# A change to a kernel

A Trainium2 kernel in Tile. Each change is traced through the code before it is run; then its result is given, and at the end why.

## The inputs

From the reference program:

~~~python
D_MODEL = 1024
BATCH = 1
SEQ = 256
DEPTH = 2
MEM_LEN = 256
D_FF = 2816
CONV_D = D_MODEL
CONV_K = 31
N_HEADS = 8
HEAD_DIM = 64
V_DIM = 2 * HEAD_DIM
QK_D = N_HEADS * 2 * HEAD_DIM
ATTN_D = N_HEADS * V_DIM
Q_BLOCK = 128
N_BUCKETS = 32
MAX_DISTANCE = 128
POOL_WINDOWS = (2, 4, 8, 16)
POOL_GROUPS = len(POOL_WINDOWS)
POOL_D = D_MODEL
POOL_GD = POOL_D // POOL_GROUPS
X_HEADS = 4
X_HEAD_DIM = D_MODEL // X_HEADS
X_D = X_HEADS * X_HEAD_DIM
N_BRANCH = 3
SPLITS = (2 * CONV_D,
          2 * CONV_D + QK_D,
          2 * CONV_D + 2 * QK_D,
          2 * CONV_D + 2 * QK_D + ATTN_D,
          2 * CONV_D + 2 * QK_D + ATTN_D + POOL_D)
IN_COLS = SPLITS[-1] + N_BRANCH * D_MODEL
RMS_EPS = 1e-6
LN_EPS = 1e-5
NEG_INF = -1e30
kernel_name = "hybrid_conv_diffattn_pool_macaron_trunk"
_drawn_inputs = setup_inputs
def setup_inputs(seed: int = 0) -> dict:
    key = jax.random.key(seed)
    ks = jax.random.split(key, 24)
    f32 = jnp.float32
    def nrm(k, shape, scale):
        return jax.random.normal(k, shape, f32) * scale
    L = DEPTH
    return {
        "x": nrm(ks[0], (BATCH, SEQ, D_MODEL), 1.0),
        "mem": nrm(ks[1], (BATCH, MEM_LEN, D_MODEL), 1.0),
        "norm_g": 1.0 + nrm(ks[2], (L, 8, D_MODEL), 0.05),
        "ffn_w1": nrm(ks[3], (L, 2, D_MODEL, D_FF), D_MODEL ** -0.5),
        "ffn_w3": nrm(ks[4], (L, 2, D_MODEL, D_FF), D_MODEL ** -0.5),
        "ffn_w2": nrm(ks[5], (L, 2, D_FF, D_MODEL), D_FF ** -0.5),
        "w_in": nrm(ks[6], (L, D_MODEL, IN_COLS), D_MODEL ** -0.5),
        "conv_dw": nrm(ks[7], (L, CONV_K, CONV_D), CONV_K ** -0.5),
        "conv_dw_b": nrm(ks[8], (L, CONV_D), 0.02),
        "conv_ln_g": 1.0 + nrm(ks[9], (L, CONV_D), 0.05),
        "conv_ln_b": nrm(ks[10], (L, CONV_D), 0.02),
        "conv_pw": nrm(ks[11], (L, CONV_D, D_MODEL), CONV_D ** -0.5),
        "attn_lam": nrm(ks[12], (L, 4, HEAD_DIM), 0.1),
        "attn_subln": 1.0 + nrm(ks[13], (L, V_DIM), 0.05),
        "attn_o": nrm(ks[14], (L, ATTN_D, D_MODEL), ATTN_D ** -0.5),
        "rel_bias": nrm(ks[15], (N_BUCKETS, N_HEADS), 0.5),
        "pool_w": nrm(ks[16], (L, POOL_GROUPS, POOL_GD, POOL_GD), POOL_GD ** -0.5),
        "pool_scale": 1.0 + nrm(ks[17], (L, POOL_D), 0.1),
        "pool_o": nrm(ks[18], (L, POOL_D, D_MODEL), POOL_D ** -0.5),
        "w_out": nrm(ks[19], (L, D_MODEL, D_MODEL), D_MODEL ** -0.5),
        "mem_norm": 1.0 + nrm(ks[20], (L, D_MODEL), 0.05),
        "xattn_q": nrm(ks[21], (L, D_MODEL, X_D), D_MODEL ** -0.5),
        "xattn_kv": nrm(ks[22], (L, D_MODEL, 2 * X_D), D_MODEL ** -0.5),
        "xattn_o": nrm(ks[23], (L, X_D, D_MODEL), X_D ** -0.5),
    }
def setup_inputs(seed=0):
    import zlib
    import numpy as np
    out = dict(_drawn_inputs(seed))
    spreads = {}
    factors = {'conv_dw_b': 2.911, 'conv_ln_b': 6.554, 'attn_lam': 3.0}
    for name, (base, spread) in spreads.items():
        noise = np.random.default_rng([zlib.crc32(name.encode()), seed]).standard_normal(out[name].shape)
        drawn = base * np.exp(spread * noise) if base else spread * noise
        out[name] = __import__('jax').numpy.asarray(drawn.astype(out[name].dtype))
    for name, factor in factors.items():
        out[name] = (out[name] * factor).astype(out[name].dtype)
    return out
~~~

## The kernel

This version passes the check below. Parts that the changes do not touch are left out, as marked.

~~~python
import bisect
import math
from collections import deque
from contextlib import ExitStack
import concourse.bass as bass
import concourse.tile as tile
from concourse import mybir
from concourse._compat import with_exitstack
from concourse.masks import make_identity
F32 = mybir.dt.float32
F32R = mybir.dt.float32r
AF = mybir.ActivationFunctionType
ALU = mybir.AluOpType
AX = mybir.AxisListType
TABLE = {AF.Silu: 0, AF.Tanh: 1, AF.Exp: 1}
P = 128
D = 1024
T = 256
NB = D // P
NPAIR = NB // 2
DFF = 2816
LAYERS = 2
# ... lines 23 to 25 left out
BUCKETS = 32
# ... lines 27 to 31 left out
CW = 256
PART_KB = 4
PE_KB = 0.65
LO_KB = 0.28
PART_BUFS = 5
STAGE_BUFS = 6
# ... lines 38 to 53 left out
def bucket_ranges():
    import numpy as np
    n = np.arange(T, dtype=np.float32)
    half = BUCKETS // 2
# ... lines 58 to 70 left out
    ps, pn = dims[0]
# ... lines 72 to 98 left out
class Plan:
# ... lines 100 to 107 left out
    def tile(self, pool, tag, bufs, shape, dt):
        t = pool.tile(list(shape), dt, name=tag, tag=tag, bufs=bufs)
        self.tag[t.tensor.name] = tag
        self.bufs[tag] = bufs
        return t
    def begin(self):
        self.open = []
    def close(self):
        self.open = None
    def add(self, queue, fn, args, kw):
# ... lines 118 to 182 left out
    def price(self, op, q, fn, outs, ins, args, kw):
# ... lines 184 to 206 left out
        if q == "ACT":
            op.func = kw.get("func")
            return (51.0 if psum else 93.0) + 0.833 * n + 93.0 * min(scal, 1) + (93.0 if "accum_out" in kw else 0.0)
# ... lines 210 to 212 left out
    def order(self):
        ops = self.ops
        for o in ops:
            for d in o.deps:
                ops[d].succ.append(o)
# ... lines 218 to 225 left out
        users, first = {}, {}
        for o in ops:
            for t in o.tiles:
                users[t] = users.get(t, 0) + 1
                first[t] = min(first.get(t, math.inf), o.due)
        waiting = {}
        for t, k in first.items():
            waiting.setdefault(self.tag[t], []).append((k, t))
# ... lines 234 to 236 left out
        got, last = set(), {}
# ... lines 238 to 245 left out
        done = []
# ... lines 247 to 265 left out
        while len(done) < len(ops):
            best = None
            for q in self.NAMES:
                f = free[q]
                pick = None
                for j, (_, i) in enumerate(avail[q]):
# ... lines 272 to 286 left out
            if best is None:
                raise RuntimeError("no instruction can go on: %d of %d" % (len(done), len(ops)))
# ... lines 289 to 297 left out
            end = t + cost
            if o.dma:
                hw = max(hw, t) + 450.0
                ring = max(ring, hw + 650.0) + o.dma / 360.0
                end = ring
            o.end = end
            for b in o.banks:
                e = bank.get(b)
                bank[b] = (max(end, e[0]) if e and e[1] == q else end, q)
            for x in o.tiles:
                g = self.tag[x]
                if x not in got:
                    got.add(x)
                    slots[g].pop(0)
                    for k, (_, y) in enumerate(waiting[g]):
# ... lines 313 to 316 left out
                last[x] = max(last.get(x, 0.0), end + CROSS_LAT)
                if not users[x]:
                    bisect.insort(slots[g], last[x])
            for s in o.succ:
                s.ready = max(s.ready, end + s.deps[o.i])
# ... lines 322 to 326 left out
            done.append(o)
        done.sort(key=lambda o: (o.start, o.i))
        return done
    def emit(self, tc):
        done = self.order()
        E = mybir.EngineType
        with tc.manual_schedule(engines={E.PE, E.DVE, E.Activation, E.Pool, E.SP}):
            for o in done:
# ... lines 335 to 337 left out
    def __init__(self, chunks, fn, dve=0.0):
        self.chunks, self.fn, self.dve = chunks, fn, dve
class Trunk:
    def __init__(self, ctx, tc, ins, out):
# ... lines 342 to 345 left out
        self.wp = pool("wp", 3)
        self.act = pool("act", ACT_BUFS)
        self.tmpp = pool("tmp", TMP_BUFS)
# ... lines 349 to 358 left out
    def t2k(self, dt=F32):
        return self.nc.tile(self.act, "t2k", ACT_BUFS, [P, 2, T], dt)
    def tmp(self, dt=F32):
        return self.nc.tile(self.tmpp, "tmp", TMP_BUFS, [P, 2, T], dt)
    def held(self):
        return self.nc.tile(self.heldp, "held", HELD_BUFS, [P, 2, T], F32)
    def mm_ps(self):
        return self.nc.tile(self.mmp, "mm", MM_BANKS, [P, 2, T], F32)
    def at_ps(self, shape=(P, 2, T)):
        return self.nc.tile(self.atp, "at", AT_BANKS, shape, F32)
    def tiny(self, shape, bufs=12):
        return self.nc.tile(self.small, "tiny" + "x".join(map(str, shape[1:])), bufs, shape, F32)
    def spawn(self, gen, urgent=True):
        self.resume((gen, 0.0))
    def resume(self, job):
        gen, late = job
        outer = self.nc.now
        while True:
# ... lines 377 to 383 left out
            elif not wait():
                self.idle.append((wait, (gen, 0.0)))
                break
        self.nc.now = outer
    def poll(self):
        again = True
        while again:
            again = False
            for i, (cond, job) in enumerate(self.idle):
                if cond():
                    del self.idle[i]
                    self.resume(job)
                    again = True
                    break
    def tick(self, dt):
        self.now += dt
        self.nc.now = self.now
        self.poll()
    def need(self, cond):
        self.poll()
        assert cond()
    def load_parts(self, spec, kbs):
        nc = self.nc
# ... lines 407 to 430 stand in the diff
        ptr, used = 0, 0
        for i, s in enumerate(self.steps):
            used += len(s.chunks)
            while ptr < len(flat) and ptr < used + AHEAD:
                loaded.setdefault(flat[ptr][0], []).append(self.load_parts(flat[ptr][1], 2 if ptr < 2 else PART_KB))
                ptr += 1
            s.fn(loaded.pop(i, []))
            kbs = sum(c[1] for c in s.chunks)
            self.room = min(self.room, 2.0) + kbs * (PE_KB - LO_KB) - s.dve
            while self.bg and self.room > 0:
                cost, fn = self.bg.popleft()
                fn()
                self.room -= cost
    def step(self, chunks, fn, dve=0.0):
        self.steps.append(Step(chunks, fn, dve))
    def later(self, cost, fn):
        self.bg.append((cost, fn))
    def flush(self):
        while self.bg:
            self.bg.popleft()[1]()
    @staticmethod
# ... lines 452 to 496 stand in the diff
        nc = self.nc
        hi, lo = self.t2k(F32R), self.t2k(F32R)
        nc.scalar.copy(hi, src)
        nc.vector.tensor_tensor(lo, src, hi.bitcast(F32), ALU.subtract)
        return hi, lo
    def split_scaled(self, src, cols, hi=None, lo=None, blocks=(0, 1)):
        nc = self.nc
        if hi is None:
            hi, lo = self.t2k(F32R), self.t2k(F32R)
        for m in blocks:
            nc.scalar.activation(out=hi[:, m, :], in_=src[:, m, :], func=AF.Copy, scale=cols[m])
            nc.vector.scalar_tensor_tensor(out=lo[:, m, :], in0=src[:, m, :], scalar=cols[m],
                                           in1=hi[:, m, :].bitcast(F32), op0=ALU.mult, op1=ALU.subtract)
        return hi, lo
    def col_sums(self, ps, src_blocks, ones, first, last):
        nc = self.nc
        n = len(src_blocks)
        for i, b in enumerate(src_blocks):
            for t in range(2):
                nc.tensor.matmul(ps[:, t:t + 1], lhsT=b[:, t * P:(t + 1) * P], rhs=ones,
                                 start=(first and i == 0 and t == 0), stop=(last and i == n - 1),
                                 skip_group_check=True)
    def inv_sqrt(self, src):
# ... lines 520 to 531 stand in the diff
    @staticmethod
    def both(b):
        return b.unsqueeze(1).broadcast_to([P, 2, T])
    def sum_add(self, st, sq, direct=1):
        nc = self.nc
        st["n"] = st.get("n", 0) + 1
        if st["n"] > NPAIR - direct:
            st.setdefault("last", []).append(sq)
            return
        if st["n"] == 1:
            st["acc"] = sq
        elif st["n"] == 2:
            a = self.held()
            nc.gpsimd.tensor_tensor(a, st["acc"], sq, ALU.add)
            st["acc"] = a
        else:
            nc.gpsimd.tensor_tensor(st["acc"], st["acc"], sq, ALU.add)
        if st["n"] == NPAIR - direct:
            nc.gpsimd.tensor_tensor(st["acc"][:, 0, :], st["acc"][:, 0, :], st["acc"][:, 1, :], ALU.add)
    def stat_add(self, st, src, direct=1):
        keep = st.get("n", 0) >= NPAIR - direct
        sq = self.held() if keep else self.tmp()
        self.nc.scalar.activation(out=sq, in_=src, func=AF.Square)
        self.sum_add(st, sq, direct)
    def stat_close(self, st, ones):
        ps = self.at_ps((P, 2))
        blocks = [st["acc"][:, 0, :]] if "acc" in st else []
        for sq in st.get("last", []):
            blocks += [sq[:, 0, :], sq[:, 1, :]]
        self.col_sums(ps, blocks, ones, True, True)
        return ps
    def y_done(self, S, p, ps):
# ... lines 564 to 581 stand in the diff
    def post_norm(self, S, ones, eps, g, after_pair):
        nc = self.nc
        for n in ("xs", "rb"):
            S.pop(n, None)
        yield -URGE
        ps = self.stat_close(S["st"], ones)
        var = self.tiny([P, 2])
        if eps is None:
            nc.vector.tensor_tensor(var, ps, S["veps"], ALU.add)
# ... lines 591 to 597 stand in the diff
            if p:
                nc.vector.tensor_tensor(t, y, self.both(rb), ALU.mult)
            for m in range(2):
                if p == 0:
                    nc.vector.tensor_tensor(t[:, m, :], y[:, m, :], rb, ALU.mult)
                nc.vector.scalar_tensor_tensor(out=self.x[p][:, m, :], in0=t[:, m, :], scalar=g[2 * p + m],
                                               in1=self.x[p][:, m, :], op0=ALU.mult, op1=ALU.add)
            after_pair(p)
            nc.now += PAIR_KEY
    def mean_square(self, st, eps):
        v = self.tiny([P, 2])
        self.nc.vector.tensor_scalar(v, self.stat_close(st, self.ones_mean), eps, None, op0=ALU.add)
        return v
    def into_deferred(self, S, l, n_post, n_pre, ones, eps):
        N = {"xs": []}
        st = {}
        g = self.gcols(*n_pre)
        def after(p):
            N["xs"].append(self.split_scaled(self.x[p], g[2 * p:2 * p + 2]))
            self.nc.now += URGE
            self.stat_add(st, self.x[p], 0)
            self.nc.now -= URGE
        yield from self.post_norm(S, ones, eps, self.gcols(l, n_post), after)
        S.clear()
        S.update(N)
        yield URGE
        v = self.mean_square(st, EPS)
        r = self.inv_sqrt(v)
        S["xvar"] = v
        S["rb"] = self.spread(r)
    def into_normed(self, S, l, n_post, n_pre, ones, eps):
        nc = self.nc
        N = {"xs": []}
        st = {}
        g = self.gcols(*n_pre)
        yield from self.post_norm(S, ones, eps, self.gcols(l, n_post), lambda p: self.stat_add(st, self.x[p]))
        r = self.inv_sqrt(self.mean_square(st, EPS))
        rb = self.spread(r)
        for p in range(NPAIR):
            t = self.tmp()
            nc.vector.tensor_tensor(t, self.x[p], self.both(rb), ALU.mult)
            N["xs"].append(self.split_scaled(t, g[2 * p:2 * p + 2]))
# ... lines 640 to 642 left out
    def gcols(self, l, n):
        return [self.ng[:, (l * 8 + n) * NB + b:(l * 8 + n) * NB + b + 1] for b in range(NB)]
    def ffn(self, l, i, S, finish, last=False, at_down=()):
        nc = self.nc
        w1, w3, w2 = self.a["ffn_w1"][l, i], self.a["ffn_w3"][l, i], self.a["ffn_w2"][l, i]
        G = []
        def evac(p1, p3):
            a, s, g = self.tmp(), self.tmp(), self.tmp()
            nc.vector.tensor_tensor(a, p1, self.both(S["rb"]), ALU.mult)
            nc.scalar.activation(out=s, in_=a, func=AF.Silu)
            nc.vector.tensor_tensor(g, p3, s, ALU.mult)
            G.append(self.split_pair(g))
        def waiting(p1, p3):
            yield lambda: "rb" in S
            evac(p1, p3)
        def up(j):
            def fn(ch):
                self.need(lambda: "xs" in S)
                if j >= 2:
                    self.need(lambda: "rb" in S)
                if j == 3 and last:
                    self.rows_prepare(l, S)
                p1, p3 = self.mm_ps(), self.mm_ps()
                rhs = self.rhs_of(S["xs"])
                self.mm_fm([(p1, ch[0], rhs, True, True), (p3, ch[1], rhs, True, True)])
                self.spawn(waiting(p1, p3))
            return fn
        for j in range(DFF // CW):
            self.step([self.chunk(w1, j * CW), self.chunk(w3, j * CW)], up(j), 1.9)
        def down(p, q, ks):
            def fn(ch):
                if p == 0 and q == 0:
                    v4 = self.tiny([P, 2])
                    nc.vector.tensor_scalar(v4, S["xvar"], 4.0 * EPS, None, op0=ALU.mult)
                    S["veps"] = v4
                if p == 1 and q == 0:
                    for f in at_down:
                        f()
# ... lines 681 to 700 stand in the diff
            for q, (k0, n) in enumerate(ks):
                self.step([self.chunk(w2, p * CW, k0, n)], down(p, q, ks))
    def mem_split(self, l, M):
        def fn(_=None):
            M["xs"] = []
            g = [self.pcol("mem_norm", l, b) for b in range(NB)]
            for p in range(NPAIR):
                t = self.tmp()
# ... lines 709 to 723 stand in the diff
            self.mm_tm(ps, ch[0], self.rhs_of(M["xs"]))
            v = self.t2k()
            self.nc.scalar.copy(v, ps)
            M["v"][p] = v
        return [self.chunk(self.a["xattn_kv"][l], D + p * CW)], fn
    def conv_ops(self, l, C, p):
        nc = self.nc
        tap = lambda b, k: self.taps[:, (l * CONV_K + k) * NB + b:(l * CONV_K + k) * NB + b + 1]
        z = C["z"][p]
        def first():
            acc = self.t2k()
            C["acc"][p] = acc
            for m in range(2):
                b = 2 * p + m
                nc.vector.tensor_scalar(acc[:, m, :], z[:, m, :], tap(b, CONV_K - 1),
                                        self.pcol("conv_dw_b", l, b), op0=ALU.mult, op1=ALU.add)
        def direct(s):
            def fn():
                acc = C["acc"][p]
                for m in range(2):
                    nc.vector.scalar_tensor_tensor(out=acc[:, m, s:], in0=z[:, m, :T - s],
                                                   scalar=tap(2 * p + m, CONV_K - 1 - s),
                                                   in1=acc[:, m, s:], op0=ALU.mult, op1=ALU.add)
            return fn
        def product(s):
            def fn():
                acc, pr = C["acc"][p], self.tmp()
# ... lines 751 to 753 left out
                nc.vector.tensor_tensor(acc[:, :, s:], acc[:, :, s:], pr[:, :, :T - s], ALU.add)
            return fn
        self.later(0.55, first)
# ... lines 757 to 761 left out
        last = p == NPAIR - 1
        def done():
            self.sum_add(C["sum"], C["acc"][p], 0)
            if last:
                self.spawn(self.conv_norm(l, C))
        self.later(0.0, done)
    def conv_norm(self, l, C):
        nc = self.nc
        yield 2.5
        mu = self.tiny([P, 2])
        nc.vector.tensor_copy(mu, self.stat_close(C["sum"], self.ones_mean))
        yield 1.0
        mb = self.spread(mu)
        st = {}
        for p in range(NPAIR):
            nc.vector.tensor_tensor(C["acc"][p], C["acc"][p], self.both(mb), ALU.subtract)
            self.stat_add(st, C["acc"][p], 0)
        yield 4.5
        r = self.inv_sqrt(self.mean_square(st, LN_EPS))
        yield 1.6
        rb = self.spread(r)
        for p in range(NPAIR):
            t = C["acc"][p]
            nc.vector.tensor_tensor(t, t, self.both(rb), ALU.mult)
            v, th = self.tmp(), self.tmp()
# ... lines 787 to 791 left out
            nc.vector.scalar_tensor_tensor(out=t, in0=th, scalar=1.0, in1=v, op0=ALU.add, op1=ALU.mult)
            hi, lo = self.t2k(F32R), self.t2k(F32R)
            nc.scalar.activation(out=hi, in_=t, func=AF.Copy, scale=0.5)
            nc.vector.scalar_tensor_tensor(out=lo, in0=t, scalar=0.5, in1=hi.bitcast(F32),
                                           op0=ALU.mult, op1=ALU.subtract)
            C["xs"].append((hi, lo))
    def mixer(self, l, S, finish, fill_mid, split_mem):
# ... lines 799 to 802 left out
        C, Q = {"z": [], "acc": [None] * NPAIR, "sum": {}, "xs": []}, {"q": [], "k": [], "v": []}
        PL, G = {"in": [], "xs": []}, {"t": {}, "m": [None] * NPAIR}
        o_conv, o_q, o_k, o_v, o_pool, o_gate = 0, 2 * D, 3 * D, 4 * D, 5 * D, 6 * D
        def fm(c0, use, dve=0.0, w=w_in, src=S):
            def fn(ch):
                self.need(lambda: len(src.get("xs", ())) == NPAIR)
                ps = self.mm_ps()
                self.mm_fm([(ps, ch[0], self.rhs_of(src["xs"]), True, True)])
                use(ps)
            self.step([self.chunk(w, c0)], fn, dve)
        def use_gt(ps):
            C["th"] = self.tmp()
            nc.scalar.activation(out=C["th"], in_=ps, func=AF.Tanh, scale=0.5)
        def use_a(p):
            def fn(ps):
                z = self.t2k()
                nc.vector.scalar_tensor_tensor(out=z, in0=C["th"], scalar=1.0, in1=ps, op0=ALU.add, op1=ALU.mult)
                C["z"].append(z)
                self.conv_ops(l, C, p)
            return fn
        for p in range(NPAIR):
            fm(o_conv + D + p * CW, use_gt)
            fm(o_conv + p * CW, use_a(p), 0.6)
        for f in fill_mid:
            self.step(*f)
        def pooling(g, u):
            w, e = WINDOWS[g], WINDOWS[g] - 1
            cur, s = u, 1
            while s < w:
                nxt = self.tmp() if 2 * s < w else self.held()
                nc.gpsimd.tensor_copy(nxt[:, :, :s], cur[:, :, :s])
                nc.gpsimd.tensor_tensor(nxt[:, :, s:], cur[:, :, s:], cur[:, :, :T - s], ALU.add)
                cur, s = nxt, 2 * s
            yield 2.0 + 2.5 * (g + 1)
            pooled = self.tmp()
            nc.vector.scalar_tensor_tensor(out=pooled, in0=cur, scalar=1.0 / w, in1=u, op0=ALU.mult, op1=ALU.subtract)
            head = self.tiny([P, 2, 16], bufs=2)
            nc.vector.tensor_tensor(head[:, :, :e], cur[:, :, :e],
                                    self.inv_cnt[:, :e].unsqueeze(1).broadcast_to([P, 2, e]), ALU.mult)
            nc.vector.tensor_tensor(pooled[:, :, :e], head[:, :, :e], u[:, :, :e], ALU.subtract)
            PL["in"].append(self.split_pair(pooled))
        def use_u(g):
            def fn(ps):
                u = self.t2k()
                nc.scalar.copy(u, ps)
                self.spawn(pooling(g, u), False)
            return fn
        for g in range(4):
            fm(o_pool + g * CW, use_u(g), 1.4)
        def grouped(g, ch):
            ps = self.mm_ps()
            self.mm_fm([(ps, ch, self.rhs_of(PL["in"], 2 * g, 2), True, True)])
            PL["xs"].append(self.split_scaled(ps, [self.pcol("pool_scale", l, 2 * g + m) for m in range(2)]))
        def keep(name):
            def fn(ps):
                t = self.t2k()
                nc.scalar.copy(t, ps)
                Q[name].append(t)
            return fn
        for p in range(NPAIR):
            fm(o_q + p * CW, keep("q"))
            fm(o_k + p * CW, keep("k"))
        def v_step(p):
            def fn(ch):
                self.need(lambda: len(PL["in"]) > p)
                grouped(p, ch[1])
                ps = self.mm_ps()
                self.mm_tm(ps, ch[0], self.rhs_of(S["xs"]))
                keep("v")(ps)
            return fn
        for p in range(NPAIR):
            self.step([self.chunk(w_in, o_v + p * CW), self.chunk(a["pool_w"][l, p], 0, 0, 2)], v_step(p), 0.8)
        H = {}
        def head(h):
# ... lines 877 to 879 left out
            for mp in range(2):
                r = slice(64 * mp, 64 * mp + 64)
                nc.tensor.matmul(sc[mp][:, :T], lhsT=q[r, m, P:], rhs=k[r, m, :], start=True, stop=True,
                                 skip_group_check=True)
                nc.tensor.matmul(sc[mp][:, T:], lhsT=q[r, m, :P], rhs=k[r, m, :P], start=False, stop=True,
                                 skip_group_check=True)
            nm, sm, rc, rl = (self.tiny([P, 4]) for _ in range(4))
            Ls = [self.tmp().rearrange("p a b -> p (a b)") for _ in range(2)]
            parts = (slice(0, T), slice(T, T + P))
            for mp in range(2):
                L = Ls[mp]
                for i, r in enumerate(parts):
                    c = slice(2 * i + mp, 2 * i + mp + 1)
                    n = r.stop - r.start
                    nc.vector.scalar_tensor_tensor(out=L[:, r], in0=sc[mp][:, r], scalar=0.125,
                                                   in1=self.bias[:, h, T - n:], op0=ALU.mult, op1=ALU.add)
                    nc.vector.tensor_reduce(out=nm[:, c], in_=L[:, r], axis=AX.X, op=ALU.max, negate=True)
                    nc.scalar.activation(out=L[:, r], in_=L[:, r], func=AF.Exp, bias=nm[:, c], accum_out=sm[:, c])
            nc.vector.reciprocal(rc, sm)
            nc.vector.tensor_scalar(rl, rc, self.nlam[:, l:l + 1], None, op0=ALU.mult)
            pr = self.held().rearrange("p a b -> p (a b)")
            for i, r in enumerate(parts):
                nc.vector.tensor_scalar(pr[:, r], Ls[0][:, r], rc[:, 2 * i:2 * i + 1], None, op0=ALU.mult)
                nc.vector.scalar_tensor_tensor(out=pr[:, r], in0=Ls[1][:, r], scalar=rl[:, 2 * i + 1:2 * i + 2],
                                               in1=pr[:, r], op0=ALU.mult, op1=ALU.add)
            yield 9.0
# ... lines 906 to 910 left out
            nc.scalar.copy(pts[:, 0, :], pt[:, 0, :])
            nc.scalar.copy(pts[:, 1, :P], pt[:, 1, :P])
            yield 2.5
            o = self.at_ps((P, 2, P))
            v, c = Q["v"][h // 2], (h % 2) * P
            nc.tensor.matmul(o[:, 0, :], lhsT=pts[:, 0, :P], rhs=v[:, 0, c:c + P], start=True, stop=True,
                             skip_group_check=True)
            nc.tensor.matmul(o[:, 1, :], lhsT=pts[:, 0, P:], rhs=v[:, 0, c:c + P], start=False, stop=False,
                             skip_group_check=True)
            nc.tensor.matmul(o[:, 1, :], lhsT=pts[:, 1, :P], rhs=v[:, 1, c:c + P], start=False, stop=True,
                             skip_group_check=True)
            ss, var = self.tiny([P, 2]), self.tiny([P, 2])
            sq, on = self.tmp(), self.held()
            for t in range(2):
                nc.scalar.activation(out=sq[:, t, :P], in_=o[:, t, :], func=AF.Square, accum_out=ss[:, t:t + 1])
# ... lines 926 to 935 left out
            xs = H["xs"]
# ... lines 937 to 952 left out
        def branch(b, p, w, src, order, dve=0.6):
# ... lines 954 to 981 left out
        def wout(p):
            def fn(ch):
                ps = self.mm_ps()
                last = p == NPAIR - 1
# ... lines 986 to 997 left out
    def cross(self, l, S, M, fill, finish):
        nc = self.nc
        a = self.a
        X = {"q": [], "xs": []}
# ... lines 1002 to 1009 left out
        def head(h, qps):
            yield lambda: "rb" in S
            q = self.held()
            nc.vector.tensor_tensor(q, qps, self.both(S["rb"]), ALU.mult)
# ... lines 1014 to 1024 left out
            for t in range(2):
                nc.scalar.activation(out=e[:, t, :], in_=s[:, t, :], func=AF.Exp, bias=nb[:, t:t + 1], scale=0.0625,
                                     accum_out=sm[:, t:t + 1])
# ... lines 1028 to 1051 left out
        def o_step(p):
            def fn(ch):
                self.need(lambda: len(X["xs"]) == NPAIR)
                ps = self.mm_ps()
                last = p == NPAIR - 1
                if last:
                    self.y_done(S, p, ps)
                self.mm_fm([(ps, ch[0], self.rhs_of(X["xs"]), True, True)], last, self.y_last(S, ps) if last else None)
                if last:
                    self.spawn(finish())
                else:
                    self.y_done(S, p, ps)
            return fn
        for p in range(NPAIR):
            self.step([self.chunk(a["xattn_o"][l], p * CW)], o_step(p))
    def pcol(self, name, l, b):
        i = self.prow[name] + l * NB + b
        return self.pc[:, i:i + 1]
    def transposed(self, src, rows, dst):
        nc = self.nc
        ps = self.at_ps((P, P))
        nc.tensor.transpose(out=ps[:, :rows], in_=src[:rows, :], identity=self.ident[:rows, :rows])
        nc.vector.tensor_copy(dst, ps[:, :rows])
    def prologue(self):
# ... lines 1076 to 1079 left out
        def rows_in(eng, src):
            tiles = [[self.t2k().rearrange("p a b -> p (a b)") for _ in range(2)] for _ in range(2)]
            for h in range(2):
                for t in range(2):
                    eng.dma_start(out=tiles[t][h], in_=src[t * P:(t + 1) * P, h * 512:(h + 1) * 512])
# ... lines 1085 to 1092 left out
        self.mhalf = c.tile([P, 4], F32, name="mhalf")
        nc.gpsimd.memset(self.mhalf, -0.5)
        self.ones_mean = c.tile([P, 1], F32, name="ones_mean")
        nc.gpsimd.memset(self.ones_mean, 1.0 / D)
        self.ones_mean4 = c.tile([P, 1], F32, name="ones_mean4")
        nc.gpsimd.memset(self.ones_mean4, 4.0 / D)
# ... lines 1099 to 1101 left out
        self.x = [c.tile([P, 2, T], F32, name="x%d" % p) for p in range(NPAIR)]
# ... lines 1103 to 1110 left out
        def row_var(rows):
            s4 = self.tiny([P, 2, 2], bufs=2)
            for t in range(2):
                for h in range(2):
                    sq = self.tmp().rearrange("p a b -> p (a b)")
                    nc.scalar.activation(out=sq, in_=rows[t][h], func=AF.Square, accum_out=s4[:, t, h:h + 1])
            ss, v = self.tiny([P, 2]), self.tiny([P, 2])
            nc.vector.tensor_tensor(ss, s4[:, :, 0], s4[:, :, 1], ALU.add)
            nc.vector.tensor_scalar(v, ss, 1.0 / D, EPS, op0=ALU.mult, op1=ALU.add)
            return v
        S = self.S
        S["xs"] = []
# ... lines 1123 to 1126 left out
        for p in range(NPAIR):
            nc.now = START_KEY + PAIR_KEY * p
            to_fm(xin, p, self.x[p])
            S["xs"].append(self.split_scaled(self.x[p], g[2 * p:2 * p + 2]))
        nc.now = 0.0
        def stats():
            yield 5.5
            S["xvar"] = row_var(xin)
            r = self.inv_sqrt(S["xvar"])
            yield 6.0
            S["rb"] = self.spread(r)
# ... lines 1138 to 1140 left out
    def prologue_params(self):
# ... lines 1142 to 1144 left out
        self.prow = {n: i * LAYERS * NB for i, n in enumerate(names)}
        rows = len(names) * LAYERS * NB + LAYERS
        pr = c.tile([P, P], F32, name="pr")
        for n in names:
            q.dma_start(out=pr[self.prow[n]:self.prow[n] + LAYERS * NB, :],
# ... lines 1150 to 1153 left out
        ndw = LAYERS * CONV_K * NB
# ... lines 1155 to 1160 left out
        yield 20.0
# ... lines 1162 to 1166 left out
        nc.vector.tensor_scalar(self.taps, self.taps, 0.5, None, op0=ALU.mult)
        self.subln = c.tile([P, LAYERS], F32, name="subln")
        for l in range(LAYERS):
            li = 0.8 - 0.6 * math.exp(-0.3 * l)
            nc.vector.tensor_scalar(self.subln[:, l:l + 1], self.pc[:, rows - LAYERS + l:rows - LAYERS + l + 1],
                                    1.0 - li, None, op0=ALU.mult)
        self.lam_in, self.rb_in = lam_in, rb_in
    def prologue_attention(self):
# ... lines 1175 to 1179 left out
        for l in range(LAYERS):
            for i in range(2):
                nc.vector.tensor_tensor(prod[:, 2 * l + i, :], lv[:, l, 2 * i, :], lv[:, l, 2 * i + 1, :], ALU.mult)
        ls = c.tile([1, LAYERS * 2], F32, name="lam_sum")
        nc.vector.tensor_reduce(out=ls, in_=prod, axis=AX.X, op=ALU.add)
# ... lines 1185 to 1187 left out
        for l in range(LAYERS):
            li = 0.8 - 0.6 * math.exp(-0.3 * l)
            nc.vector.scalar_tensor_tensor(out=nl[:, l:l + 1], in0=le[:, 2 * l + 1:2 * l + 2], scalar=-li,
                                           in1=le[:, 2 * l:2 * l + 1], op0=ALU.add, op1=ALU.subtract)
        one_row = c.tile([1, P], F32, name="one_row")
        nc.gpsimd.memset(one_row, 1.0)
        yield 12.0
        ps = self.at_ps((P, LAYERS))
        nc.tensor.matmul(ps, lhsT=one_row, rhs=nl, start=True, stop=True)
# ... lines 1197 to 1201 left out
        for b, lo, hi in bucket_ranges():
            nc.gpsimd.tensor_copy(bv[:, T - hi:T - lo], rb_in[:, b:b + 1].broadcast_to([HEADS, hi - lo]))
# ... lines 1204 to 1213 left out
        yield 20.0
# ... lines 1215 to 1220 left out
    def prologue_memory(self):
        nc, a = self.nc, self.a
        q = nc.gpsimd
        self.mem_dram = self.dram.tile([NPAIR, P, 2, T], F32, name="mem_dram")
        mrows = self.rows_in(q, a["mem"][0])
        r = self.inv_sqrt(self.row_var(mrows))
        for t in range(2):
            for h in range(2):
                nc.vector.tensor_scalar(mrows[t][h], mrows[t][h], r[:, t:t + 1], None, op0=ALU.mult)
        yield 20.0
        for p in range(NPAIR):
            m = self.held()
            yield 2.0
            self.to_fm(mrows, p, m)
            q.dma_start(out=self.mem_dram[p], in_=m)
    def rows_prepare(self, l, S):
        nc = self.nc
        S["gb"] = [self.t2k() for _ in range(2)]
        g = self.a["norm_g"][l, 7]
        for i in range(2):
            nc.sync.dma_start(out=S["gb"][i].rearrange("p a b -> p (a b)"),
                              in_=g[i * 2 * T:(i + 1) * 2 * T].partition_broadcast(P))
        S["xt"], S["yg"] = [], []
        S["ss"] = self.tiny([P, 2, NPAIR], bufs=1)
        def turn(p):
            def fn():
                ps = self.at_ps()
                for t in range(2):
                    for m in range(2):
                        nc.tensor.transpose(out=ps[:, t, m * P:(m + 1) * P], in_=self.x[p][:, m, t * P:(t + 1) * P],
                                            identity=self.ident)
                o = self.t2k()
                nc.scalar.copy(o, ps)
                S["xt"].append(o)
# ... lines 1255 to 1282 stand in the diff
        self.prologue()
        self.run()
        self.nc.emit(self.tc)
    def layers(self):
        S = self.S
        M = [{"k": {}, "v": {}} for _ in range(LAYERS)]
        k = lambda l, *ps: [self.mem_k(l, M[l], p) for p in ps]
        v = lambda l, *ps: [self.mem_v(l, M[l], p) for p in ps]
        split = lambda l: ([], self.mem_split(l, M[l]))
        def setup():
            yield 8.0
            self.spawn(self.prologue_params(), False)
            yield 25.0
            self.spawn(self.prologue_attention(), False)
# ... lines 1297 to 1305 stand in the diff
                     at_down=[split(0)[1]] if l == 0 else [])
            for f in at_norm[l]:
                self.step(*f)
            self.mixer(l, S, lambda l=l: self.into_deferred(S, l, 3, (l, 4), self.ones_mean, 4.0 * EPS), in_mixer[l], split(l))
            for f in before_q[l]:
                self.step(*f)
# ... lines 1312 to 1324 stand in the diff
_INS = ["x", "mem", "norm_g", "ffn_w1", "ffn_w3", "ffn_w2", "w_in", "conv_dw", "conv_dw_b", "conv_ln_g", "conv_ln_b",
        "conv_pw", "attn_lam", "attn_subln", "attn_o", "rel_bias", "pool_w", "pool_scale", "pool_o", "w_out",
        "mem_norm", "xattn_q", "xattn_kv", "xattn_o"]
def kernel(**inputs):
    import numpy as np
    import concourse.bacc as bacc
    from concourse.bass_utils import run_bass_kernel_spmd
    nc = bacc.Bacc("TRN2", target_bir_lowering=False, num_devices=1)
    arrays, ins = {}, {}
    for name in _INS:
        v = np.ascontiguousarray(inputs[name])
        arrays["in_%s_dram" % name] = v
        ins[name] = nc.dram_tensor("in_%s_dram" % name, v.shape, mybir.dt.from_np(v.dtype), kind="ExternalInput").ap()
    out = nc.dram_tensor("out_0_dram", (1, T, D), F32, kind="ExternalOutput").ap()
    with tile.TileContext(nc) as tc:
        trunk_kernel(tc, ins, out)
    r = run_bass_kernel_spmd(nc, [arrays], core_ids=[0])
    return r.results[0]["out_0_dram"]
~~~

## The check

Each version is built for the chip and then run in the instruction-level simulator with its race detector on. The run must end, and the outputs must be finite and agree with the reference within bounds. A version can fail by a data race, a semaphore race, a deadlock, NaN or inf, wrong values, a read of memory that it has not written, or a refusal by the build. The simulator fills memory that was never written with NaN and refuses most reads of bytes that still belong to an earlier tile. Tile gives a tile its slot at its first write; tiles of one tag take their slots in the order in which the code first writes them, while other ready work may be reordered; a deadlock over slots is found when the kernel is built.

## Change 1, to the kernel above

~~~diff
--- before.py
+++ after.py
@@ -407,24 +407,27 @@
         nc.free_key = True
         src, nk = spec
         stages = []
+        cols = src.shape[2]
+        kbs = kbs * CW // cols
+        view = lambda t, n: t.rearrange("p k c -> p (k c)").rearrange("p (k c) -> p k c", c=cols)[:, :n, :]
         for k0 in range(0, nk, kbs):
             n = min(kbs, nk - k0)
-            st = nc.tile(self.wp, "wst", STAGE_BUFS, [P, PART_KB, CW], F32)
-            nc.sync.dma_start(out=st[:, :n, :], in_=src[:, k0:k0 + n, :])
-            stages.append(st[:, :n, :])
+            st = view(nc.tile(self.wp, "wst", STAGE_BUFS, [P, PART_KB, CW], F32), n)
+            nc.sync.dma_start(out=st, in_=src[:, k0:k0 + n, :])
+            stages.append(st)
         out = []
         for w in stages:
             n = w.shape[1]
-            hi = nc.tile(self.wp, "whi", PART_BUFS, [P, PART_KB, CW], F32R)
-            lo = nc.tile(self.wp, "wlo", PART_BUFS, [P, PART_KB, CW], F32R)
-            nc.scalar.copy(hi[:, :n, :], w)
-            nc.vector.tensor_tensor(lo[:, :n, :], w, hi[:, :n, :].bitcast(F32), ALU.subtract)
+            hi = view(nc.tile(self.wp, "whi", PART_BUFS, [P, PART_KB, CW], F32R), n)
+            lo = view(nc.tile(self.wp, "wlo", PART_BUFS, [P, PART_KB, CW], F32R), n)
+            nc.scalar.copy(hi, w)
+            nc.vector.tensor_tensor(lo, w, hi.bitcast(F32), ALU.subtract)
             out += [(hi[:, i, :], lo[:, i, :]) for i in range(n)]
         nc.free_key = False
         return out
     @staticmethod
-    def chunk(w, c0, k0=0, nk=NB):
-        return (w[k0 * P:(k0 + nk) * P, c0:c0 + CW].rearrange("(kb p) c -> p kb c", p=P), nk)
+    def chunk(w, c0, k0=0, nk=NB, cols=CW):
+        return (w[k0 * P:(k0 + nk) * P, c0:c0 + cols].rearrange("(kb p) c -> p kb c", p=P), nk)
     def run(self):
         flat = [(i, c) for i, s in enumerate(self.steps) for c in s.chunks]
         loaded = {}
@@ -452,45 +455,48 @@
     def half(xs, kb):
         hi, lo = xs[kb // 2]
         return hi[:, kb % 2, :], lo[:, kb % 2, :]
-    def mm_fm(self, jobs, by_block=False, after_block=None):
+    def mm_fm(self, jobs, by_block=False, after_block=None, blocks=(0, 1)):
         nc = self.nc
         nk = max(len(j[1]) for j in jobs)
         if by_block:
-            order = [(m, kb, j) for j in jobs for m in range(2) for kb in range(nk)]
+            order = [(m, kb, j) for j in jobs for m in blocks for kb in range(nk)]
         else:
-            order = [(m, kb, j) for kb in range(nk) for j in jobs for m in range(2)]
+            order = [(m, kb, j) for kb in range(nk) for j in jobs for m in blocks]
         for m, kb, (ps, chunk, rhs, first, last) in order:
             n = len(chunk)
             if kb >= n:
                 continue
             xh, xl = rhs[kb]
-            wh, wl = (w[:, m * P:(m + 1) * P] for w in chunk[kb])
+            wh, wl = (w[:, (m - blocks[0]) * P:(m - blocks[0] + 1) * P] for w in chunk[kb])
             self.tick(PE_KB / 2)
             nc.begin()
             for j, (l, r) in enumerate(((wh, xh), (wh, xl), (wl, xh))):
                 nc.tensor.matmul(ps[:, m, :], lhsT=l, rhs=r,
-                                 start=(first and kb == 0 and m == 0 and j == 0),
+                                 start=(first and kb == 0 and m == blocks[0] and j == 0),
                                  stop=(last and kb == n - 1 and j == 2),
                                  skip_group_check=True)
             nc.close()
             if after_block and last and kb == n - 1:
                 after_block(m)
-    def mm_tm(self, ps, chunk, rhs, first=True, last=True):
+    def mm_tm(self, ps, chunk, rhs, first=True, last=True, by_block=False, after_block=None):
         nc = self.nc
         n = len(chunk)
-        for kb in range(n):
+        order = [(t, kb) for t in range(2) for kb in range(n)] if by_block else \
+            [(t, kb) for kb in range(n) for t in range(2)]
+        for t, kb in order:
             xh, xl = rhs[kb]
             whi, wlo = chunk[kb]
-            for t in range(2):
-                self.tick(PE_KB / 2)
-                nc.begin()
-                s = slice(t * P, (t + 1) * P)
-                for j, (l, r) in enumerate(((xh, whi), (xl, whi), (xh, wlo))):
-                    nc.tensor.matmul(ps[:, t, :], lhsT=l[:, s], rhs=r,
-                                     start=(first and kb == 0 and t == 0 and j == 0),
-                                     stop=(last and kb == n - 1 and j == 2),
-                                     skip_group_check=True)
-                nc.close()
+            s = slice(t * P, (t + 1) * P)
+            self.tick(PE_KB / 2)
+            nc.begin()
+            for j, (l, r) in enumerate(((xh, whi), (xl, whi), (xh, wlo))):
+                nc.tensor.matmul(ps[:, t, :], lhsT=l[:, s], rhs=r,
+                                 start=(first and kb == 0 and t == 0 and j == 0),
+                                 stop=(last and kb == n - 1 and j == 2),
+                                 skip_group_check=True)
+            nc.close()
+            if after_block and last and kb == n - 1:
+                after_block(t)
     def rhs_of(self, xs, k0=0, n=NB):
         return [self.half(xs, kb) for kb in range(k0, k0 + n)]
     def split_pair(self, src):
@@ -520,12 +526,14 @@
         r = self.tiny([P, 2])
         self.nc.gpsimd.tensor_tensor(r, src, self.mhalf[:, :2], ALU.pow)
         return r
-    def spread(self, r):
+    def spread(self, r, in_psum=False):
         nc = self.nc
         ps = self.at_ps((P, 2, P))
         for t in range(2):
             nc.tensor.matmul(ps[:, t, :], lhsT=r[:, t:t + 1].broadcast_to([P, P]), rhs=self.ident,
                              start=(t == 0), stop=True, skip_group_check=True)
+        if in_psum:
+            return ps.rearrange("p a b -> p (a b)")
         b = nc.tile(self.small, "spread", 5, [P, T], F32)
         nc.scalar.copy(b, ps.rearrange("p a b -> p (a b)"))
         return b
@@ -564,18 +572,16 @@
         nc = self.nc
         if p == 0:
             S["y"], S["st"] = [], {}
+        S["y"].append(self.t2k())
         if p < NPAIR - 1:
             self.stat_add(S["st"], ps)
-            y = self.t2k()
-            nc.scalar.copy(y, ps)
-            S["y"].append(y)
-        else:
-            S["y"].append(ps)
+            nc.scalar.copy(S["y"][p], ps)
     def y_last(self, S, ps):
         def fn(m):
             if m == 0:
                 S["sq"] = self.held()
             self.nc.scalar.activation(out=S["sq"][:, m, :], in_=ps[:, m, :], func=AF.Square)
+            self.nc.scalar.copy(S["y"][-1][:, m, :], ps[:, m, :])
             if m == 1:
                 self.sum_add(S["st"], S["sq"])
         return fn
@@ -591,7 +597,7 @@
         else:
             nc.vector.tensor_scalar(var, ps, eps, None, op0=ALU.add)
         r = self.inv_sqrt(var)
-        rb = self.spread(r)
+        rb = self.spread(r, True)
         for p in range(NPAIR):
             t = self.tmp()
             y = S["y"][p]
@@ -681,20 +687,20 @@
                 if q == 0:
                     S["ps"] = self.mm_ps()
                 k0, n = ks[q]
-                mm = self.mm_tm if last else lambda *a: self.mm_fm([a])
-                mm(S["ps"], ch[0], self.rhs_of(G, k0, n), q == 0, q == len(ks) - 1)
-                if q < len(ks) - 1:
+                first, end = q == 0, q == len(ks) - 1
+                close = end and p == NPAIR - 1
+                if last:
+                    self.mm_tm(S["ps"], ch[0], self.rhs_of(G, k0, n), first, end, close,
+                               (lambda t: self.rows_done(S, p, S["ps"], t)) if end else None)
                     return
-                if last:
-                    self.rows_done(S, p, S["ps"])
-                else:
+                if close:
                     self.y_done(S, p, S["ps"])
-                    if p == NPAIR - 1:
-                        done = self.y_last(S, S["ps"])
-                        done(0)
-                        done(1)
-                if p == NPAIR - 1:
+                self.mm_fm([(S["ps"], ch[0], self.rhs_of(G, k0, n), first, end)], close,
+                           self.y_last(S, S["ps"]) if close else None)
+                if close:
                     self.spawn(finish())
+                elif end:
+                    self.y_done(S, p, S["ps"])
             return fn
         ks = [(0, 8), (8, 8), (16, 6)]
         for p in range(NPAIR):
@@ -709,15 +715,16 @@
                 self.nc.sync.dma_start(out=t, in_=self.mem_dram[p])
                 M["xs"].append(self.split_scaled(t, g[2 * p:2 * p + 2]))
         return fn
-    def mem_k(self, l, M, p):
+    def mem_k(self, l, M, p, blocks=(0, 1)):
         def fn(ch):
-            self.need(lambda: "xs" in M)
+            assert "xs" in M
             ps = self.mm_ps()
-            self.mm_fm([(ps, ch[0], self.rhs_of(M["xs"]), True, True)])
-            k = self.t2k()
-            self.nc.scalar.copy(k, ps)
-            M["k"][p] = k
-        return [self.chunk(self.a["xattn_kv"][l], p * CW)], fn
+            self.mm_fm([(ps, ch[0], self.rhs_of(M["xs"]), True, True)], blocks=blocks)
+            if p not in M["k"]:
+                M["k"][p] = self.t2k()
+            self.nc.scalar.copy(M["k"][p][:, blocks[0]:blocks[-1] + 1, :], ps[:, blocks[0]:blocks[-1] + 1, :])
+        c0 = p * CW + blocks[0] * P
+        return [self.chunk(self.a["xattn_kv"][l], c0, cols=P * len(blocks))], fn
     def mem_v(self, l, M, p):
         def fn(ch):
             ps = self.mm_ps()
@@ -1255,28 +1262,28 @@
             return fn
         for p in range(NPAIR):
             self.later(0.5, turn(p))
-    def rows_done(self, S, p, ps):
+    def rows_done(self, S, p, ps, t):
         nc = self.nc
         sq = self.tmp()
-        for t in range(2):
-            nc.scalar.activation(out=sq[:, t, :], in_=ps[:, t, :], func=AF.Square, accum_out=S["ss"][:, t, p:p + 1])
-        y = self.t2k()
-        nc.vector.tensor_tensor(y, ps, self.both(S["gb"][p // 2][:, p % 2, :]), ALU.mult)
-        S["yg"].append(y)
-    def epilogue(self, S):
+        nc.scalar.activation(out=sq[:, t, :], in_=ps[:, t, :], func=AF.Square, accum_out=S["ss"][:, t, p:p + 1])
+        if t == 0:
+            S["yg"].append(self.t2k())
+        nc.vector.tensor_tensor(S["yg"][p][:, t, :], ps[:, t, :], S["gb"][p // 2][:, p % 2, :], ALU.mult)
+        if p == NPAIR - 1:
+            self.rows_out(S, t)
+    def rows_out(self, S, t):
         nc = self.nc
         s, v = self.tiny([P, 2]), self.tiny([P, 2])
-        nc.vector.tensor_reduce(out=s, in_=S["ss"], axis=AX.X, op=ALU.add)
-        nc.vector.scalar_tensor_tensor(out=v, in0=s, scalar=4.0 / D, in1=S["veps"], op0=ALU.mult, op1=ALU.add)
-        r = self.inv_sqrt(v)
-        for p in range(NPAIR):
-            o = self.tmp()
-            for t in range(2):
-                nc.vector.scalar_tensor_tensor(out=o[:, t, :], in0=S["yg"][p][:, t, :], scalar=r[:, t:t + 1],
-                                               in1=S["xt"][p][:, t, :], op0=ALU.mult, op1=ALU.add)
-            (nc.sync, nc.scalar)[p % 2].dma_start(
-                out=self.out[0, :, p * CW:(p + 1) * CW].rearrange("(t q) c -> q t c", q=P), in_=o)
-        yield 0.0
+        nc.vector.tensor_reduce(out=s[:, :1], in_=S["ss"][:, t:t + 1, :], axis=AX.X, op=ALU.add)
+        nc.vector.scalar_tensor_tensor(out=v[:, :1], in0=s[:, :1], scalar=4.0 / D, in1=S["veps"][:, t:t + 1],
+                                       op0=ALU.mult, op1=ALU.add)
+        r = self.tiny([P, 2])
+        nc.gpsimd.tensor_tensor(r[:, :1], v[:, :1], self.mhalf[:, :1], ALU.pow)
+        for p in range(NPAIR):
+            o = S["yg"][p][:, t, :]
+            nc.vector.scalar_tensor_tensor(out=o, in0=o, scalar=r[:, :1], in1=S["xt"][p][:, t, :],
+                                           op0=ALU.mult, op1=ALU.add)
+            (nc.sync, nc.scalar)[p % 2].dma_start(out=self.out[0, t * P:(t + 1) * P, p * CW:(p + 1) * CW], in_=o)
     def build(self):
         self.S = {}
         self.layers()
@@ -1297,9 +1304,10 @@
             yield 10.0
             self.spawn(self.prologue_memory(), False)
         self.setup = setup
-        at_norm = {0: k(0, 0, 1, 2), 1: k(1, 3) + v(1, 0, 1)}
+        half = lambda l, p, m: [self.mem_k(l, M[l], p, (m,))]
+        at_norm = {0: k(0, 0, 1) + half(0, 2, 0), 1: half(1, 3, 0) + v(1, 0, 1)}
         in_mixer = {0: k(0, 3) + v(0, 0), 1: []}
-        before_q = {0: v(0, 1), 1: v(1, 2)}
+        before_q = {0: v(0, 1) + half(0, 2, 1), 1: v(1, 2) + half(1, 3, 1)}
         after_q = {0: v(0, 2, 3) + [split(1)], 1: v(1, 3)}
         for l in range(LAYERS):
             self.ffn(l, 0, S, lambda l=l: self.into_normed(S, l, 1, (l, 2), self.ones_mean4, None),
@@ -1312,13 +1320,13 @@
             self.cross(l, S, M[l], after_q[l],
                        lambda l=l: self.into_deferred(S, l, 5, (l, 6), self.ones_mean, EPS))
             if l + 1 < LAYERS:
-                for f in k(1, 0):
+                for f in k(1, 0) + half(1, 1, 0):
                     self.step(*f)
                 self.ffn(l, 1, S, lambda l=l: self.into_deferred(S, l, 7, (l + 1, 0), self.ones_mean4, None))
-                for f in k(1, 1, 2):
+                for f in half(1, 1, 1) + k(1, 2):
                     self.step(*f)
             else:
-                self.ffn(l, 1, S, lambda: self.epilogue(S), last=True)
+                self.ffn(l, 1, S, None, last=True)
 @with_exitstack
 def trunk_kernel(ctx: ExitStack, tc: tile.TileContext, ins, out):
     Trunk(ctx, tc, ins, out).build()
~~~

### Trace

1. The diff, hunk by hunk.
   - `load_parts`/`chunk`: a column width `cols`, and `view` reshaping the `wst`, `whi` and `wlo` tiles.
   - `mm_fm`: a `blocks` argument. `mm_tm`: a flat `order`, `by_block`, `after_block`.
   - `spread`: may return its PSUM tile (tag `at`).
   - `y_done`/`y_last`: the fourth `y` becomes a `t2k` copy instead of an `mm` bank.
   - `post_norm`: `rb` now in PSUM.
   - ffn `down`: the last pair runs by block.
   - `mem_k`: half chunks into a shared `t2k`; `need` becomes `assert`.
   - `rows_done`/`rows_out`: output per row half `t`, in place in `yg`; `epilogue` goes.
   - `layers`: k(0,2), k(1,3) and k(1,1) are split in halves.

2. Weight view. For `cols` 256, `kbs * CW // cols` gives 4 (or 2 for the first two chunks) as before, and the view is [P, 4, 256] cut to n. For `cols` 128 it gives 8. The tile's 1024 elements become [P, 8, 128], and nk = 8 makes one stage of n = 8. That is 8·128·4 = 4096 bytes, the tile's full 4 KiB per partition. The DMA source is [P, 8, 128], the same shape. `out` gets 8 pairs of [P, 128] slices, so `len(chunk)` is 8. `view` is called for each tile and captures only `cols`, so nothing goes stale. A half chunk uses one `whi` slot rather than two. This closes.

3. Does `blocks=(1,)` pick the right columns? `c0 = p * CW + blocks[0] * P`: for p = 3, m = 1 it is 896. The weight slice is `(m - blocks[0]) * P`, columns 0 to 128 of the loaded part, and the result goes to `ps[:, 1, :]`. `start` fires at `m == blocks[0]`, kb 0, j 0, so the bank's bits are cleared once. The Trainium skill's PSUM page says `first_mm` clears the bank's bits, and later matmuls overwrite where they are clear and add where set. The copy reads only `ps[:, 1:2, :]`, so the unwritten half is never read. For blocks (0, 1) every expression reduces to the old one.

4. Are both halves of each k tile written before a head reads it? Layer 0: k0, k1 and the first half of k2 in `at_norm`, k3 in `in_mixer`, the second half of k2 in `before_q`, all queued before `self.cross`. Layer 1: k0 and half of k1 precede ffn(0,1), the other half and k2 follow it, half of k3 is in `at_norm[1]` and its rest in `before_q[1]`. `if p not in M["k"]` makes the tile once. All four tiles are complete.

5. Can `assert "xs" in M` fire? `M["xs"]` is made synchronously in `mem_split`'s `fn`. Layer 0's runs through `at_down` at p = 1, q = 0 of the first ffn, ahead of `at_norm[0]`. Layer 1's is in `after_q[0]`, given to `cross` ahead of `k(1, 0)`. Nothing waits on an idle generator, so the lost `poll` does not decide it. How `cross` places its fill is left out, but the former `k(1, 0)` had the same requirement.

6. Is `y_last` still right? `y_done` appends an unwritten `t2k` for p = 3, and `y_last` copies blocks 0 and 1 into `S["y"][-1]`. In `o_step` and `down`, `y_done` precedes `mm_fm`, so the index is 3. In `wout` those lines are left out; the printed `last` is the same variable. Both halves are copied before `finish()` is spawned. For p < 3 the copy is into `S["y"][p]`, appended just above. The Square of block 0 reads the bank while block 1 still accumulates; reads leave the bits alone, and Tile orders accesses of one bank by two engines.

7. `rb` in PSUM: does any Vector instruction now take two PSUM tensors? The skill's PSUM page says the second would read as zeros. The readers in `post_norm` are `tensor_tensor(t, y, self.both(rb), ALU.mult)` and `tensor_tensor(t[:, m, :], y[:, m, :], rb, ALU.mult)`. All four `y` are `t2k` in SBUF after step 6, so each has one PSUM input. `t` is SBUF. GpSimd does not touch `rb`. The other `spread` calls (`S["rb"]` and `mb` among them) keep the default and the SBUF copy, including `evac`, where `p1` is in PSUM. The copy to `y[3]` is what closes this.

8. Could the `at` bank held by `rb` lock? It is freed after the multiply for p = 3. Between its write and that multiply the generator makes `tmp`, split and square tiles; the next `at_ps` of the same chain, in `mean_square`, comes after the loop. `stat_close`'s bank is freed by the `var` operation before it. The chain needs no second bank while holding `rb`. `AT_BANKS` and the `at` users interleaved there cannot all be read, so this stays a small risk. An `mm` bank is freed earlier in exchange.

9. `t2k` slots. `ACT_BUFS` is left out, so demands are compared. Before, ffn(1,0) holds layer 1's split memory (8), `xs` (8), `G` up to 22 and three k tiles: 41. After, the same. ffn(0,1) rises from 39 to 40, below that. In the down phase `xs` is free by its last matmul, and the extra `y` makes 22 + 8 + 3 + 4 = 37. The last ffn has 22 + 2 + 4 and four `yg`, as before. No printed demand exceeds one already met there. In the mixer the extra `y` comes at the last `wout` pair, after q, k, v and the branch inputs are spent.

10. `mm_tm` in the last ffn. q = 0 has `first` true: start at kb 0, t 0, j 0; t = 1 meets clear bits and overwrites. For p = 3, q = 2 the order is t = 0 with kb 0..5, then t = 1, with `first` false, so nothing is cleared. `after_block` fires at kb = 5 for each t, only when `end`. For p < 3 it fires for t = 0, then the t = 1 matmuls finish and it fires again. Default calls (`v_step`, `mem_v`) keep the old order.

11. `rows_done` and `rows_out`. `yg[p]` is made at t = 0, each half written at its own t. At p = 3, t = 0, `rows_out` reads `ss[:, 0:1, :]`, whose four columns were written by accumulators for p = 0..3. The reduction is [P, 1, 4] to [P, 1]. `v`, `s` and `r` are written and read in column 0 only; `veps[:, t:t+1]` was written at p = 0, q = 0. `pow` has SBUF operands on GpSimd. The final operation works on identical in and out access patterns, so there is no shifted overlap. `yg` half 0 for all four pairs is complete, and later t = 1 work touches other columns.

12. Is `S["xt"]` full by then? Its four `later` jobs start at j = 3, and the old `epilogue` ran inside the same final step's `fn`, so it indexed the same list in that step. Seven up steps and eleven down steps precede it. Destination rows `t * P:(t + 1) * P` with `xt[p][:, t, :]` match the layout of `turn`; the eight stores are disjoint. `finish` is None but the `last` path returns before `spawn(finish())`.

13. Timing of fills: the work before the mixer falls from 2·8·0.65·1.5 = 15.6 to 13.0 µs, and after ffn(0,1) from 10.4 to 7.8. `S["xs"]` is set in `into_deferred` after yields of `-URGE` only, and `rb` is asserted two up steps (20.8 µs) later. The handling of yields is left out; nothing printed makes either assertion fire.

14. Weighing. No certain fault was found. The riskiest new access is the PSUM read of `rb` beside `y[3]`, closed by `self.nc.scalar.copy(S["y"][-1][:, m, :], ps[:, m, :])`. The remaining doubt is a slot deadlock over `at` or `t2k` with unseen counts. The forecast is a pass.

Verdict before the run: it passes the check (chance of passing: 80 in 100).

### Result

The version passed the check.

## Why change 1 passed

A near version was refused by the build:

~~~text
AssertionError: tensor_tensor: in0 and in1 cannot both be in PSUM; an instruction reads at most one non-scalar input from PSUM (copy one to SBUF first)
  line 1350, in kernel: trunk_kernel(tc, ins, out)
  line 1334, in trunk_kernel: Trunk(ctx, tc, ins, out).build()
  line 1294, in build: self.nc.emit(self.tc)
  line 336, in emit: f(*a, **k)
~~~

From that version to this one:

~~~diff
--- before.py
+++ after.py
@@ -573,11 +573,8 @@
         if p == 0:
             S["y"], S["st"] = [], {}
+        S["y"].append(self.t2k())
         if p < NPAIR - 1:
             self.stat_add(S["st"], ps)
-            y = self.t2k()
-            nc.scalar.copy(y, ps)
-            S["y"].append(y)
-        else:
-            S["y"].append(ps)
+            nc.scalar.copy(S["y"][p], ps)
     def y_last(self, S, ps):
         def fn(m):
@@ -585,4 +582,5 @@
                 S["sq"] = self.held()
             self.nc.scalar.activation(out=S["sq"][:, m, :], in_=ps[:, m, :], func=AF.Square)
+            self.nc.scalar.copy(S["y"][-1][:, m, :], ps[:, m, :])
             if m == 1:
                 self.sum_add(S["st"], S["sq"])
~~~

`spread(r, True)` now returns its PSUM tile, so in `post_norm` every multiply by `rb` has one PSUM operand already. The other operand, `y = S["y"][p]`, must therefore be in SBUF for all four pairs. The passing kernel kept the last pair as `S["y"].append(ps)`, a PSUM bank. What protected it there was `nc.scalar.copy(b, ps.rearrange("p a b -> p (a b)"))`, which put `rb` in SBUF.

The near version has the PSUM `rb` and still appends `ps` for the last pair. The build refused it: "in0 and in1 cannot both be in PSUM". The traceback ends in `emit`, which names no instruction of the kernel, but the two versions differ only in the last pair's `y`, and the one printed instruction that reads it beside `rb` is `nc.vector.tensor_tensor(t, y, self.both(rb), ALU.mult)` at p = 3, where `y` is that bank. For p = 0 to 2 that version already copied `y` to `t2k`.

This version appends `self.t2k()` for every pair and fills the fourth with `self.nc.scalar.copy(S["y"][-1][:, m, :], ps[:, m, :])` for m = 0 and 1, before `finish()` is spawned in `down` and `o_step`. One PSUM input remains.

The limit comes from the message. The Trainium skill's PSUM page gives the same limit and says that a second PSUM input reads as zeros with no error; that outcome is not run here.

On a chip. No chip run of this version is shown, and a pass in the simulator leaves that open.

The trace in hindsight. The forecast was right. Step 7 decided it: with `rb` in PSUM it asked whether two PSUM inputs meet, and closed on all four `y` being `t2k`; step 6 supplied the writes and their order. The near run confirms that closing line.



The result settles the open doubts of steps 8 and 9 for this build: no slot deadlock over `at` or `t2k`, though `AT_BANKS` and `ACT_BUFS` are not printed. It also settles step 13, where no `need` failed.

Steps 5, 6, 8, 9 and 13 leaned in part on left-out lines: the placing of fill in `cross`, the body of `wout`, the two slot counts and the handling of yields. Step 13 reasoned on `into_deferred` alone, while the tail of `into_normed` is left out.

To carry over. When a change leaves an operand in PSUM instead of copying it to SBUF, check every Vector instruction that reads it for a second PSUM tensor input, the last trip of a loop included, where the other operand may come from a different place.
